# A change to a kernel

A Trainium2 kernel in Tile for eight cores. Each change is traced through the code before it is run; then its result is given, and at the end why.

## The inputs

From the reference program:

~~~python
D_MODEL = 1024
BATCH = 1
SEQ = 256
DEPTH = 2
GRID_W = 64
CTX_LEN = 256
EPS = 1e-6
ROPE_THETA = 10000.0
ROT_DIM = 32
Q_BLOCK = 128
DA_HEADS = 6
DA_DIM = ROT_DIM
DA_VDIM = 2 * DA_DIM
DA_W = DA_HEADS * DA_VDIM
MLA_HEADS = 6
MLA_Q_RANK = 256
MLA_KV_RANK = 128
MLA_NOPE = 64
MLA_ROPE = ROT_DIM
MLA_VDIM = 64
MLA_W = MLA_HEADS * MLA_VDIM
HG_HEADS = 4
HG_KDIM = 128
HG_VDIM = 64
HG_CHUNK = 64
HG_KW = HG_HEADS * HG_KDIM
HG_VW = HG_HEADS * HG_VDIM
FORGET_FLOOR = 1e-30
D_MIX = DA_W + MLA_W + HG_VW
D_IN = 3 * DA_W + MLA_Q_RANK + MLA_KV_RANK + MLA_ROPE + 3 * HG_KW + 2 * HG_VW
D_FF = 4 * D_MODEL
N_MOD = 6
kernel_name = 'hybrid_parallel_group_dit_block'
_drawn_inputs = setup_float32
def setup_float32(seed: int = 0) -> dict:
    key = jax.random.key(0)
    ks = jax.random.split(key, 24)
    f32 = jnp.float32
    def nrm(k, shape, scale):
        return jax.random.normal(k, shape, f32) * scale
    return {
        'x': nrm(ks[0], (BATCH, SEQ, D_MODEL), 1.0),
        'c': nrm(ks[1], (BATCH, D_MODEL), 1.0),
        'ctx': nrm(ks[2], (BATCH, CTX_LEN, D_MODEL), 1.0),
        'c_ctx': nrm(ks[3], (D_MODEL,), 1.0),
        'w_mod': nrm(ks[4], (DEPTH, D_MODEL, N_MOD * D_MODEL), 0.5 * D_MODEL ** -0.5),
        'b_mod': nrm(ks[5], (DEPTH, N_MOD * D_MODEL), 0.01),
        'g_mix': 1.0 + nrm(ks[6], (DEPTH, D_MODEL), 0.05),
        'g_mlp': 1.0 + nrm(ks[7], (DEPTH, D_MODEL), 0.05),
        'w_in': nrm(ks[8], (DEPTH, D_MODEL, D_IN), D_MODEL ** -0.5),
        'w_out': nrm(ks[9], (DEPTH, D_MIX, D_MODEL), D_MIX ** -0.5),
        'da_lambda': nrm(ks[10], (DEPTH, 4, DA_DIM), 0.1),
        'da_subln_g': 1.0 + nrm(ks[11], (DEPTH, DA_VDIM), 0.05),
        'mla_g_cq': 1.0 + nrm(ks[12], (DEPTH, MLA_Q_RANK), 0.05),
        'mla_g_ckv': 1.0 + nrm(ks[13], (DEPTH, MLA_KV_RANK), 0.05),
        'mla_w_uq': nrm(ks[14], (DEPTH, MLA_Q_RANK, MLA_HEADS * (MLA_NOPE + MLA_ROPE)), MLA_Q_RANK ** -0.5),
        'mla_w_ukv': nrm(ks[15], (DEPTH, MLA_KV_RANK, MLA_HEADS * (MLA_NOPE + MLA_VDIM)), MLA_KV_RANK ** -0.5),
        'hg_lower_bounds': 1.0 + nrm(ks[16], (2, DEPTH, HG_KW), 0.1),
        'hg_norm_g': 1.0 + nrm(ks[17], (DEPTH, HG_VDIM), 0.05),
        'w_ff1': nrm(ks[18], (DEPTH, D_MODEL, D_FF), D_MODEL ** -0.5),
        'w_ff2': nrm(ks[19], (DEPTH, D_FF, D_MODEL), D_FF ** -0.5),
        'g_final': 1.0 + nrm(ks[20], (D_MODEL,), 0.05),
    }
def setup_float32(seed=0):
    import zlib
    import numpy as np
    out = dict(_drawn_inputs(seed))
    spreads = {}
    factors = {'g_mix': 3.174,
     'da_lambda': 5.566,
     'da_subln_g': 5.664,
     'mla_g_cq': 8.0,
     'mla_g_ckv': 8.0,
     'hg_lower_bounds': 8.0,
     'hg_norm_g': 8.0}
    for name, (base, spread) in spreads.items():
        noise = np.random.default_rng([zlib.crc32(name.encode()), seed]).standard_normal(out[name].shape)
        drawn = base * np.exp(spread * noise) if base else spread * noise
        out[name] = jnp.asarray(drawn.astype(out[name].dtype))
    for name, factor in factors.items():
        out[name] = (out[name] * factor).astype(out[name].dtype)
    return out
def setup_inputs():
    return {k: jnp.asarray(v).astype(jnp.bfloat16) for k, v in setup_float32(0).items()}
~~~

## The kernel

This version passes the check below. Parts that the changes do not touch are left out, as marked.

~~~python
import math
import numpy as np
import ml_dtypes
from concourse import mybir, bass
AF = mybir.ActivationFunctionType
ALU = mybir.AluOpType
AX = mybir.AxisListType
BF = mybir.dt.bfloat16
HF = mybir.dt.float16
F32 = mybir.dt.float32
ALL = ("core_a", "core_b", "hbm")
GROUPS = [list(range(8))]
EPS = 1e-6
T = 32
LNF = math.log(1e-30)
LV = (1, 2, 4, 8, 16, 32, 64)
def input_shard_spec():
    return {
        "w_ff1": (None, None, ALL),
        "w_ff2": (None, ALL, None),
    }
def _const_tables():
# ... lines 23 to 25 left out
    def add(name, a):
        nonlocal n
        cols[name] = (n, n + a.shape[1])
        parts.append(a.astype(np.float32))
        n += a.shape[1]
# ... lines 31 to 54 left out
    for B in LV:
        j = np.arange(64)[None, :]
        b, i = j // B, j % B
        same = (s // (2 * B)) == b
# ... lines 59 to 62 left out
def _rope_tables():
    tok = np.arange(256)
    inv = (10000.0 ** (-np.arange(8, dtype=np.float32) / 8)).astype(np.float32)
    row = (tok // 64).astype(np.float32)
    col = (tok % 64).astype(np.float32)
    p = np.arange(128) % 32
    ax, f = p // 16, p % 8
    pos = np.where(ax[:, None] == 0, row[None, :], col[None, :]).astype(np.float32)
    ang = pos * inv[f][:, None]
    return np.concatenate([np.cos(ang), np.sin(ang)], axis=1).astype(np.float32)
def kernel(tc, ins, outs):
    nc = tc.nc
    from contextlib import ExitStack
    es = ExitStack()
    with es:
        W = es.enter_context(tc.sbuf_pool(name="w", bufs=1))
        WK = es.enter_context(tc.sbuf_pool(name="wk", bufs=2))
        PS = es.enter_context(tc.psum_pool(name="ps", bufs=3))
        PSH = es.enter_context(tc.psum_pool(name="psh", bufs=2))
        PSA = es.enter_context(tc.psum_pool(name="psa", bufs=1))
        K(nc, tc, ins, outs, W, WK, PS, PSH, PSA).run()
class K:
    def __init__(self, nc, tc, ins, outs, W, WK, PS, PSH, PSA):
        self.nc, self.tc, self.ins, self.out = nc, tc, ins, outs[0]
        self.W, self.WK, self.PS, self.PSH, self.PSA = W, WK, PS, PSH, PSA
    def mm(self, out, lhsT, rhs, start=False, stop=True):
        self.nc.tensor.matmul(out, lhsT=lhsT, rhs=rhs, start=start, stop=stop, skip_group_check=True)
    def zero(self, ps, n, p0=0, p1=128):
        self.mm(ps, self.zeros[:, 0:p1 - p0], self.zeros[:, 0:n], start=True)
    def ps(self, dt=F32, n=512):
        return self.PS.tile([128, n], dt, name="mm", tag="mm")
    def acc(self, kind):
        return self.PSA.tile([128, 512], F32, name="acc" + kind, tag="acc" + kind)
    def wk(self, shape, dt, name, bufs=None):
        return self.WK.tile(shape, dt, name=name, tag=name, **({"bufs": bufs} if bufs else {}))
    def bcast(self, dst, src, pattern_in, pattern_out, stream=None, kind="repeat"):
        with self.tc.collective(replica_groups=GROUPS, shared_outs=[dst], sems=1, stream=stream) as cc:
            inc = cc.remote_dma_broadcast_einops(dst, src, remote_sem=cc.sems[0], **{kind: pattern_in + " -> " + pattern_out})
            cc.wait_inc(cc.sems[0], inc, acquire=[dst])
    def ld(self, out, src, ax=None, n=1):
        if n == 1:
            return self.nc.sync.dma_start(out=out, in_=src)
        w = out.shape[ax] // n
        for i in range(n):
            c = (slice(None),) * ax + (slice(i * w, (i + 1) * w),)
            self.nc.sync.dma_start(out=out[c], in_=src[c])
    def load_first(self):
        nc, W, ins = self.nc, self.W, self.ins
        self.pid = pid = nc.sync.partition_id()
        tab, self.cc = _const_tables()
        self.identb = W.tile([128, 128], BF, name="identb")
        self.cin = W.tile([128, 8, 2], BF, name="cin")
# ... lines 115 to 118 left out
        self.xo = self.WK.tile([64, 1024], BF, name="xo", tag="hid", bufs=1)
# ... lines 120 to 123 left out
        self.gm = W.tile([128, 5, 8], BF, name="gm")
# ... lines 125 to 127 left out
        self.ctab = W.tile([128, tab.shape[1]], HF, name="ctab")
        self.ctab_d = nc.inline_tensor(tab, name="ctab_d")
        self.rope_d = nc.inline_tensor(_rope_tables(), name="rope_d")
        self.rope = W.tile([128, 512], F32, name="rope")
        self.ropeo = W.tile([32, 2, T], F32, name="ropeo")
    def load_gain(self, i, name, l=None):
        src = self.ins[name] if l is None else self.ins[name][l]
        self.ld(self.gm[:, i, :], src.rearrange("(k p) -> p k", p=128))
    def tl(self, l, name, shape, dt=BF):
        self.wl[l][name] = self.W.tile(shape, dt, name=f"{name}{l}")
        return self.wl[l][name]
    def load_mod(self, l, js):
        v = self.ins["w_mod"][l].rearrange("(p k) c -> p k c", p=128)
        if js[0] == 0:
            self.wmod[l] = self.WK.tile([128, 8, 6, 128], BF, name=f"wmod{l}", tag="wmod", bufs=1)
            self.bmod[l] = self.W.tile([128, 6], BF, name=f"bmod{l}")
        for j in js:
            c = bass.ds(self.pid * 128 + j * 1024, 128)
            self.ld(self.wmod[l][:, :, j, :], v[:, :, c], 1, 2)
            self.ld(self.bmod[l][:, j:j + 1], self.ins["b_mod"][l, c].rearrange("(p o) -> p o", o=1))
    def win(self, l):
        return self.ins["w_in"][l].rearrange("(k p) c -> p k c", p=128)
    def load_lat(self, l):
        ins = self.ins
        wlat = self.tl(l, "wlat", [128, 8, 416])
        self.ld(wlat, self.win(l)[:, :, 1152:1568], 1, 8)
        sv = self.tl(l, "sv", [128, 8])
        self.ld(sv[:, 0:2], ins["mla_g_cq"][l].rearrange("(k p) -> p k", p=128))
        self.ld(sv[:, 2:3], ins["mla_g_ckv"][l].rearrange("(k p) -> p k", p=128))
# ... lines 157 to 172 left out
        ins, v, pid, sv = self.ins, self.win(l), self.pid, self.wl[l]["sv"]
# ... lines 174 to 196 left out
    def load_layer_b(self, l):
        ins = self.ins
        d = self.wl[l]
        wo = d["wo"] = self.WK.tile([128, 8, 1024], BF, name=f"wo{l}", tag="wo", bufs=1)
        src = ins["w_out"][l]
# ... lines 202 to 206 left out
        w1 = d["w1"] = self.WK.tile([128, 8, 512], BF, name=f"w1{l}", tag="w1", bufs=1)
        self.ld(w1, ins["w_ff1"][l].rearrange("(k p) c -> p k c", p=128), 1, 8)
        w2 = d["w2"] = self.WK.tile([128, 4, 1024], BF, name=f"w2{l}", tag="w2", bufs=1)
        for i in range(2):
            c = slice(512 * i, 512 * i + 512)
            self.ld(w2[:, :, c], ins["w_ff2"][l].rearrange("(k p) c -> p k c", p=128)[:, :, c], 1, 4)
    def gate_loads(self, src):
        t = self.wk([1, 16], src.dtype, "junk", bufs=4)
        return self.nc.sync.dma_start(out=t[:, 0:src.shape[1]], in_=src)
    def setup(self):
        nc, W = self.nc, self.W
        nc.scalar.preload_act_table_set("natural_log_exp_and_others")
        self.zeros = W.tile([128, 512], BF, name="zeros")
        nc.vector.memset(self.zeros[:], 0.0)
        self.ones = W.tile([128, 128], BF, name="ones")
        nc.vector.memset(self.ones[:], 1.0)
        self.epsb = W.tile([128, 1], F32, name="epsb")
        nc.vector.memset(self.epsb[:], EPS)
        self.epsy = W.tile([128, 1], F32, name="epsy")
        nc.vector.memset(self.epsy[:], EPS / 4096)
        self.zb = W.tile([128, 1], F32, name="zb")
        nc.vector.memset(self.zb[:], 0.0)
        self.onerow = W.tile([128, 1], F32, name="onerow")
# ... lines 230 to 232 left out
        self.MA64, self.MA32 = ([W.tile([128, 256], HF, name=f"MA{B}_{g}") for g in range(2)] for B in (64, 32))
# ... lines 234 to 242 left out
        self.sc = W.tile([128, 8, 2], HF, name="sc")
        nc.vector.tensor_tensor(self.sc[:].rearrange("p k g -> p (k g)"), e[:], cin, ALU.mult)
        self.xT = [W.tile([128, 8, T], F32, name=f"xT{g}") for g in range(2)]
# ... lines 246 to 248 left out
        for g in range(2):
            nc.vector.tensor_copy(self.xT[g][:], pt[:, 0:512].rearrange("p (k g t) -> p g k t", k=8, g=2)[:, g])
    def tab(self, name):
        a, b = self.cc[name]
        return self.ctab[:, a:b]
    def warm(self, n):
        for _ in range(n):
            i = self.nc.tensor.matmul(self.bank[0:64, :], lhsT=self.zeros[:, 0:64], rhs=self.zeros[:], start=True, stop=True,
                                      skip_group_check=True)
            self.tc.keep_in_program_order(i)
    def mods(self, l, js):
        nc, W = self.nc, self.W
        n, j0 = len(js), js[0]
        if l == 0 and j0 == 0:
            self.warm(8)
        ps = self.ps()
        for i, j in enumerate(js):
            for k in range(8):
                self.mm(ps[:, 2 * i:2 * i + 2], self.wmod[l][:, k, j, :], self.sc[:, k, :], start=(k == 0))
        own = W.tile([128, n, 2], F32, name=f"modown{l}{j0}")
        nc.vector.tensor_tensor(own[:], ps[:, 0:2 * n].rearrange("p (i g) -> p i g", g=2),
                                self.bmod[l][:, j0:j0 + n].unsqueeze(2).to_broadcast([128, n, 2]), ALU.add)
        if l == 0 and j0 == 0:
            with self.tc.issue_after(self.gate_loads(own[0:1, :, :].rearrange("p i g -> p (i g)")).ins):
                self.load_qkv(0)
        m = W.tile([128, 8, n, 2], F32, name=f"mod{l}{j0}")
        self.bcast(m[:].rearrange("p r i g -> p r (i g)"), own[:].rearrange("p i g -> p (i g)"), "R p c", "S p R c", stream="m")
        yield 4.0
        for j in js:
            self.mod[l, j] = m[:, :, j - j0, :]
        for u, (jj, gi) in enumerate(((1, l), (4, 2 + l))):
            if jj in js:
                A = self.modA[l, u] = W.tile([128, 8, 2], F32, name=f"modA{l}{u}")
                nc.vector.scalar_tensor_tensor(A[:], self.mod[l, jj], 1.0,
                                               self.gm[:, gi, :].unsqueeze(2).to_broadcast([128, 8, 2]), ALU.add, ALU.mult)
        yield 0.3
        if 0 in js:
            yield ("set", f"mod{l}")
        if 5 in js:
            yield ("set", f"modb{l}")
    def layer_prep(self, l):
        nc, W = self.nc, self.W
        d = self.wl[l]
        li = 0.8 - 0.6 * math.exp(-0.3 * l)
        gf = d["gf"] = W.tile([128, 3], F32, name=f"gf{l}")
# ... lines 294 to 301 left out
        lb = d["lb"] = W.tile([128, 2], F32, name=f"lb{l}")
# ... lines 303 to 306 left out
        nl = d["nlam"] = W.tile([128, 1], F32, name=f"nlam{l}")
# ... lines 308 to 316 left out
        gv = d["gv"] = self.W.tile([128, 3], F32, name=f"gv{l}")
# ... lines 318 to 320 left out
    def key_up(self, l):
        nc, d = self.nc, self.wl[l]
        pt = self.ps(BF, 1024)
        for h in range(6):
            nc.tensor.transpose(pt[0:64, h * 128:(h + 1) * 128], d["wukv"][:, h * 128:h * 128 + 64], self.identb[:])
        wk = d["wukT"] = self.W.tile([64, 6, 128], BF, name=f"wukT{l}")
        nc.vector.tensor_copy(wk[:].rearrange("p h c -> p (h c)"), pt[0:64, 0:768])
    def norm(self, l, g, u):
        nc = self.nc
        x = self.xT[g]
        A, B = (lambda: self.modA[l, u][:, :, g].unsqueeze(2).to_broadcast([128, 8, T]),
# ... lines 332 to 350 left out
        h = self.W.tile([128, 8, T], BF, name=f"h{l}{g}{u}")[:] if u else self.hh[l][:, g]
        nc.vector.tensor_tensor(h, xa[:], B(), ALU.add)
        yield 0.8
        return h
    def recip(self, out, src):
        self.nc.scalar.activation(out, src, AF.Ln)
        self.nc.scalar.activation(out, out, AF.Exp, scale=-1.0)
    def rstd(self, src, scale, shape, name, eps=None):
        nc = self.nc
        r = self.wk(shape, F32, name)
        p = shape[0]
        nc.scalar.activation(r[:], src, AF.Ln, bias=(eps or self.epsb)[0:p, :], scale=scale)
        nc.scalar.activation(r[:], r[:], AF.Exp, scale=-0.5)
        return r
    def latents(self, l, gs, h, need_q):
        nc, d = self.nc, self.wl[l]
        G = len(gs)
# ... lines 368 to 380 left out
        ls = self.W.tile([128, 4, n], F32, name="ls" + tag)
# ... lines 382 to 394 left out
        lat = self.W.tile([128, 2, G, T], HF, name="lat" + tag)
# ... lines 396 to 405 left out
        latg = self.W.tile([128, 2, G, 8, T], HF, name="latg" + tag)
# ... lines 407 to 415 left out
    def ckt_of(self, l, g):
        nc = self.nc
        yield 3.0
        ckt = self.W.tile([128, 2, 128], HF, name=f"ckt{l}{g}")
        pt = self.ps(HF, 1024)
        for j in range(2):
            nc.tensor.transpose(pt[:, j * 128:(j + 1) * 128], self.latg[l, g][:, 0, 4 * j:4 * j + 4, :].rearrange("p r t -> p (r t)"), self.ident)
        nc.vector.tensor_copy(ckt[:].rearrange("p j c -> p (j c)"), pt[:, 0:256])
        self.ckt[l, g] = ckt
        yield ("set", f"lat{l}{g}")
    def queries(self, l, gs, ls, r):
        nc, d = self.nc, self.wl[l]
        G = len(gs)
        n = G * T
        tag = f"{l}{gs[0]}"
        cqn = self.W.tile([128, 2, n], HF, name="cqn" + tag)
# ... lines 432 to 438 left out
        qn = self.W.tile([64, 6 * n], HF, name="qn" + tag)
# ... lines 440 to 445 left out
        for i, g in enumerate(gs):
            qr = self.qr[l, g] = self.W.tile([33, 192], HF, name=f"qr{l}{g}")
# ... lines 448 to 460 left out
        qa = self.W.tile([128, G, 192], HF, name="qa" + tag)
        nc.scalar.copy(qa[:].rearrange("p g (h t) -> p g h t", t=T), pa[:, 0:6 * n].rearrange("p (h g t) -> p g h t", g=G, t=T))
        yield 0.6
        for i, g in enumerate(gs):
            self.qa[l, g] = qa[:, i, :]
            yield ("set", f"q{l}{g}")
    def rope_small(self, dst, src, nh):
        nc = self.nc
        b = self.wk([32, 192], HF, "rsb")[:, 0:nh * T]
# ... lines 470 to 480 left out
    def gate(self, l, gs, h):
        nc, d = self.nc, self.wl[l]
        yield 11.0 if l == 0 else 1.0
        G = len(gs)
# ... lines 485 to 498 left out
        sg = self.W.tile([128, 4, G, T], F32, name=f"sg{l}{gs[0]}")
# ... lines 500 to 505 left out
    def proj(self, l, g, hT, need_q):
        nc, d = self.nc, self.wl[l]
        rhs = lambda k: hT[:, k, :]
        P = {}
# ... lines 510 to 515 left out
        nc.vector.tensor_scalar(f[64:128, :], pz[64:128, 0:256][:, ::-1], LNF, None, ALU.max)
        if need_q:
            pq = self.ps()
            for k in range(8):
                self.mm(pq[0:64, 0:256], d["wQ"][:, k, :], rhs(k), start=(k == 0))
        yield 0.7
        nc.scalar.activation(f[:], f[:], AF.Exp, scale=-1.0)
        nc.scalar.activation(f[:], f[:], AF.Ln, bias=1.0)
        nc.scalar.activation(f[:], f[:], AF.Exp, scale=-1.0)
        if need_q:
            qs = self.wk([128, 256], HF, "qs")
            nc.scalar.copy(qs[0:64, :], pq[0:64, 0:256])
            nc.scalar.copy(qs[64:128, :], pq[0:64, 0:256][:, ::-1])
        yield 1.0
        if l:
            nc.vector.tensor_scalar(f[:], f[:], d["lb"][:, 1:2], d["lb"][:, 0:1], ALU.mult, ALU.add)
        nc.vector.tensor_scalar(f[:], f[:], 1e-30, None, ALU.max)
        KF = self.W.tile([128, 256], HF, name=f"KF{l}{g}")
        nc.vector.tensor_scalar(KF[:], f[:], -1.0, 1.0, ALU.mult, ALU.add)
        P["f"], P["KF"] = f, KF
        yield 0.6
        if need_q:
            QG = self.W.tile([128, 2, 256], HF, name=f"QG{l}{g}")
            nc.gpsimd.memset(QG[:], 0.0)
            for dd in range(2):
                rr = slice(64 * dd, 64 * dd + 64)
                (nc.vector if dd else nc.gpsimd).tensor_tensor(QG[rr, dd, :], qs[rr, :], f[rr, :], ALU.mult)
            kb = self.wk([64, 256], HF, "kb")
            nc.scalar.copy(kb[:], KF[64:128, ::-1])
            yield 0.4
            nc.vector.tensor_tensor(kb[:], kb[:], KF[0:64, :], ALU.add)
            P["qs"], P["kb"], P["QG"] = qs, kb, QG
        yield ("spawn", self.proj_a(l, g, hT, need_q))
        Va = self.W.tile([128, 2, 128], HF, name=f"Va{l}{g}")
        hV = self.W.tile([128, 2, 64], HF, name=f"hV{l}{g}")
        nc.gpsimd.memset(Va[:, :, 64:128], 64.0)
        pv = self.ps()
        for j in range(2):
            for k in range(8):
                self.mm(pv[:, j * 128:(j + 1) * 128], hT[:, k, 128 * j:128 * j + 128], d["wV"][:, k, :], start=(k == 0))
        pvv = pv[:, 0:256].rearrange("p (j c) -> p j c", j=2)
        nc.scalar.copy(Va[:, :, 0:64], pvv[:, :, 0:64])
        nc.vector.tensor_copy(hV[:], pvv[:, :, 64:128])
        self.Va[l, g] = Va
        yield ("set", f"kv{l}{g}")
        yield 2.0
        hVr = self.W.tile([128, 2, 64], HF, name=f"hVr{l}{g}")
        pv = self.ps()
# ... lines 564 to 566 left out
        self.hV[l, g], self.hVr[l, g] = hV, hVr
# ... lines 568 to 570 left out
    def proj_a(self, l, g, hT, need_q):
# ... lines 572 to 576 left out
        Kt = self.W.tile([128, 256], HF, name=f"Kt{l}{g}")
        Qt = self.W.tile([128, 256], HF, name=f"Qt{l}{g}")
# ... lines 579 to 588 left out
        for i, nm, t in rows:
            self.mm(p2[:, i * 256:(i + 1) * 256], self.tab("sel" + nm), a[:], start=True, stop=(g == 0))
            if g == 1:
                self.mm(p2[:, i * 256:(i + 1) * 256], self.tab("rot" + nm), b[:])
        for i, nm, t in rows:
            nc.scalar.activation(t[0:97, :], p2[0:97, i * 256:(i + 1) * 256], AF.Identity,
                                 bias=(self.onerow if nm == "k" else self.zb)[0:97, :])
        self.Kt[l, g], self.Qt[l, g] = Kt, Qt
        yield 1.2
        yield ("set", f"k{l}{g}")
        if g:
            self.load_more(l)
    def hg(self, l, g, P, need_q):
        nc = self.nc
        if g and l == 0:
            yield 2.5
        KF, Tt = P["KF"], P["f"]
        hV, hVr = self.hV[l, g], self.hVr[l, g]
        if l and not g:
            yield ("wait", "hn11")
        Ts = [Tt]
        for B in LV:
            nb = 128 // B
            tv = Ts[-1][:, 0:2 * nb].rearrange("p (b h) -> p b h", h=2)
            Tn = self.wk([128, nb], F32, f"T{B}")
            nc.gpsimd.tensor_tensor(Tn[:], tv[:, :, 0], tv[:, :, 1], ALU.mult)
            Ts.append(Tn)
        if need_q:
            QG = P["QG"]
            o = self.bank[64:128, 256 * g:256 * g + 256]
            if g == l:
                self.zero(self.bank[64:128, :], 512, 64, 128)
            ph = self.hgp()
            for j in range(2):
                self.mm(ph[:, j * 128:(j + 1) * 128], P["kb"][:, j * 128:(j + 1) * 128], P["qs"][0:64, j * 128:(j + 1) * 128], start=True)
            MA = self.wk([128, 256], HF, "MA", bufs=3)
            nc.vector.tensor_tensor(MA[:].rearrange("p (j c) -> p j c", j=2), ph[:, 0:256].rearrange("p (j c) -> p j c", j=2),
                                    self.ident.unsqueeze(1).to_broadcast([128, 2, 128]), ALU.mult)
            def diag(MA=MA):
                for j in range(2):
                    self.mm(o[:, j * 128:(j + 1) * 128], hV[:, j, :], MA[:, j * 128:(j + 1) * 128])
            after = diag
            yield 0.4
        for u, B in enumerate(LV + (128,)):
            nb = 128 // B
            tv = Ts[u][:, 0:2 * nb].rearrange("p (b h) -> p b h", h=2)
            v = lambda ap, B=B: ap.rearrange("p (b h i) -> p b h i", h=2, i=B)
            if need_q:
                ph = self.hgp()
                MA = self.wk([128, 256], HF, "MA", bufs=3)
                if B < 128:
                    for j in range(2):
                        c = slice(j * 128, (j + 1) * 128)
                        self.mm(ph[:, c].rearrange("p (d b i) -> p d b i", d=2, i=B), KF[:, c],
                                QG[:, :, c].rearrange("p d (b h i) -> p d b h i", h=2, i=B)[:, :, :, 1, :], start=True)
                else:
                    self.mm(ph[:, 0:256].rearrange("p (d c) -> p d c", d=2), KF[:, 0:128], QG[:, :, 128:256], start=True)
            kv = v(KF[:])[:, :, 0, :]
            if g == 0 or B < 128:
                (nc.vector if need_q else nc.gpsimd).tensor_tensor(kv, kv, tv[:, :, 1:2].to_broadcast([128, nb, B]), ALU.mult)
            if need_q and (g == 1 or B < 128):
                for dd in range(2):
                    rr = slice(64 * dd, 64 * dd + 64)
                    qv = v(QG[rr, dd, :])[:, :, 1, :]
                    (nc.vector if dd else nc.gpsimd).tensor_tensor(qv, qv, tv[rr, :, 0:1].to_broadcast([64, nb, B]), ALU.mult)
            if need_q:
                if B == 64:
                    MA = self.MA64[g]
                    nc.scalar.copy(MA[0:64, :], ph[0:64, 0:256])
                elif B == 32:
                    MA = self.MA32[g]
                    for b in range(2):
                        w = lambda ap: ap[64 * b:64 * b + 32, 0:256].rearrange("p (d c) -> p d c", c=64)[:, :, 32 * b:32 * b + 32]
                        nc.scalar.copy(w(MA), w(ph))
                elif B < 128:
                    mk = self.tab("m%d" % B).unsqueeze(1).to_broadcast([128, 4, 64])
                    nc.vector.tensor_tensor(MA[:].rearrange("p (d c) -> p d c", c=64),
                                            ph[:, 0:256].rearrange("p (d c) -> p d c", c=64), mk, ALU.mult)
                else:
                    nc.scalar.copy(MA[:], ph[:, 0:256])
                after()
                def after(MA=MA, B=B, v=v):
                    if B == 128:
                        self.mm(o[:, 128:256], hV[:, 0, :], MA[:, 0:128])
                        self.mm(o[:, 0:128], hVr[:, 0, :], MA[:, 128:256][:, ::-1])
                        return
                    bi = lambda ap: ap.rearrange("p (b i) -> p b i", i=B)
                    for j in range(2):
                        m = lambda x, d: MA[:, x * 128 + d * 64:x * 128 + d * 64 + 64]
                        oo = v(o[:, j * 128:(j + 1) * 128])
                        self.mm(oo[:, :, 1, :], hV[:, j, :], bi(m(j, 0)))
                        self.mm(oo[:, :, 0, :], hVr[:, 1 - j, :], bi(m(1 - j, 1))[:, ::-1, ::-1])
                yield 0.85
            else:
                yield 0.4
        if need_q:
            after()
        if g == 0:
            self.KFc[l] = KF
            yield ("set", f"kfc{l}")
        else:
            yield ("wait", f"kfc{l}")
            KFc = self.KFc[l]
            MX = self.wk([128, 2, 512], HF, "MX", bufs=1)
            for j in range(2):
                ph = self.hgp()
                self.mm(ph[:], KFc[:, j * 128:(j + 1) * 128], QG[:].rearrange("p d c -> p (d c)"), start=True)
                (nc.vector.tensor_copy if j else nc.scalar.copy)(MX[:, j, :], ph[:])
            yield 0.8
            for j in range(2):
                self.mm(o[:, 0:256], self.hV[l, 0][:, j, :], MX[:, j, 0:256])
                self.mm(o[:, 0:256], self.hVr[l, 0][:, j, :], MX[:, j, 256:512][:, ::-1])
        if need_q:
            yield 0.4
            nc.scalar.activation(self.ys[l, g][64:128, :], o[:, 0:256], AF.Copy, scale=1.0 / 64)
            yield 0.4
            yield ("set", f"hg{l}{g}")
    def hgp(self):
        return self.PSH.tile([128, 512], F32, name="hgp", tag="hgp")
    def da(self, l, g):
        nc, d, ys = self.nc, self.wl[l], self.ys[l, g]
        yield ("wait", f"kv{l}0")
        yield ("wait", f"k{l}0")
        yield ("wait", f"k{l}{g}")
        if g and l == 0:
            yield 2.0
        kgs = (0,) if g == 0 else (0, 1)
        nk = 256 * len(kgs)
        Q = self.Qt[l, g]
        nm = self.wk([128, 4], BF, "nm")
        for qt in range(2):
            for c in range(2):
                ps = self.ps()
                for i, kg in enumerate(kgs):
                    self.mm(ps[:, i * 256:(i + 1) * 256], Q[64 * c:64 * c + 32, qt * 128:(qt + 1) * 128],
                            self.Kt[l, kg][64 * c:64 * c + 32, :], start=True)
                u = c * 2 + qt
                nc.vector.tensor_reduce(nm[:, u:u + 1], ps[:, 0:nk], AX.X, ALU.max, negate=True)
                yield 0.45
        pm = self.ps()
        for c in range(2):
            for qt in range(2):
                u = c * 2 + qt
                self.mm(pm[32 + 64 * c:33 + 64 * c, qt * 128:(qt + 1) * 128], nm[:, u:u + 1], self.ident, start=True)
        for c in range(2):
            r = slice(32 + 64 * c, 33 + 64 * c)
            nc.scalar.activation(Q[r, :], pm[r, 0:256], AF.Copy, scale=1.0 / 64)
        yield 0.8
        if g and l == 0:
            yield ("wait", "da00")
        OT = self.acc("d")
        self.zero(OT[:], 512)
        pend = None
        for kg in kgs:
            for c in range(2):
                ps = self.ps()
                r = slice(64 * c, 64 * c + 33)
                for kt in range(2):
                    self.mm(ps[:, kt * 256:(kt + 1) * 256], self.Kt[l, kg][r, kt * 128:(kt + 1) * 128], Q[r, :], start=True)
                pt = self.wk([128, 512], HF, "pt", bufs=3)
                nc.scalar.activation(pt[:], ps[:], AF.Exp, scale=32 ** -0.5)
                if pend:
                    pend()
                def pend(c=c, kg=kg, pt=pt):
                    for kt in range(2):
                        self.mm(OT[:, c * 256:(c + 1) * 256], self.Va[l, kg][:, kt, :], pt[:, kt * 256:(kt + 1) * 256])
                yield 0.7
        pend()
        yield 0.4
        rl = self.wk([64, 512], F32, "rl", bufs=1)
        self.recip(rl[:], OT[64:128, :])
        yield 1.2
        t0 = self.wk([64, 256], F32, "dt0", bufs=1)
        t1 = self.wk([64, 256], F32, "dt1", bufs=1)
        nc.vector.tensor_tensor(t0[:], OT[0:64, 0:256], rl[:, 0:256], ALU.mult)
        nc.vector.scalar_tensor_tensor(t1[:], OT[0:64, 256:512], d["nlam"][0:64, :], rl[:, 256:512], ALU.mult, ALU.mult)
        nc.vector.tensor_tensor(ys[0:64, :], t0[:], t1[:], ALU.add)
        yield 1.1
        yield ("set", f"da{l}{g}")
    def mla(self, l, g):
# ... lines 769 to 794 left out
        OL = self.acc("m")
# ... lines 796 to 811 left out
        on = self.wk([128, 192], HF, "mon")
# ... lines 813 to 819 left out
        Y = self.Y[l, g]
# ... lines 821 to 823 left out
    def outproj(self, l, g, yr):
        nc, d = self.nc, self.wl[l]
        Y = self.Y[l, g]
# ... lines 827 to 856 left out
    def resid(self, l, g, po, j, d0=0, d1=8):
        nc = self.nc
        c = slice(d0, d1)
        t = self.wk([128, 8, T], F32, "rt", bufs=1)
        nc.vector.tensor_tensor(t[:, c], po[:, 0:(d1 - d0) * T].rearrange("p (d t) -> p d t", t=T),
                                self.mod[l, j][:, c, g].unsqueeze(2).to_broadcast([128, d1 - d0, T]), ALU.mult)
        nc.vector.tensor_tensor(self.xT[g][:, c], self.xT[g][:, c], t[:, c], ALU.add)
    def mlp(self, l, g):
        nc, d = self.nc, self.wl[l]
        h = yield from self.norm(l, g, 1)
        hT = self.gather_h(l, g, h, 1)
        yield ("set", f"hm{l}{g}")
        if l:
            self.warm(14)
        yield 3.4
        if g and l == 0:
            yield ("wait", "mm00")
        hid = self.wk([128, 4, 256], BF, "hid", bufs=1)
# ... lines 875 to 881 left out
            nc.vector.tensor_tensor(hid[:, f, :], rl[:], ps[:, 0:256], ALU.mult)
        rcs = []
        for hf in range(2):
            sd = self.WK.tile([128, 8, 4, T], HF, name=f"sd{l}{g}{hf}", tag=f"sd{hf}", bufs=2)
            pss = [self.ps() for _ in range(2)]
            if hf == 0:
                for ps in pss:
                    self.zero(ps, 512)
            for fs in ((0, 1, 2), (3,)) if hf == 0 else ((0, 1, 2, 3),):
                for q, ps in enumerate(pss):
                    for i in range(2):
                        dd = hf * 4 + q * 2 + i
                        for f in fs:
                            self.mm(ps[:, i * 256:(i + 1) * 256], d["w2"][:, f, dd * 128:(dd + 1) * 128], hid[:, f, :], start=(hf == 1 and f == 0))
            yield 1.8
            for q, ps in enumerate(pss):
                src = ps[:].rearrange("p (i s t) -> p s i t", i=2, t=T)
                dst = sd[:, :, 2 * q:2 * q + 2, :]
                if q:
                    nc.scalar.copy(dst, src)
                else:
                    nc.vector.tensor_copy(dst, src)
            rc = self.WK.tile([128, 8, 4 * T], HF, name=f"rc{l}{g}{hf}", tag=f"rc{hf}", bufs=2)
            self.bcast(rc[:], sd[:].rearrange("p s d t -> p s (d t)"), "R p S c", "S p R c", stream=f"r{g}{hf}", kind="rearrange")
            rcs.append(rc)
            yield 0.1
        yield ("set", f"mm{l}{g}")
        if l:
            self.warm(3)
        yield 2.0
        for hf, rc in enumerate(rcs):
            po = self.ps()
            for r in range(8):
                self.mm(po[:, 0:128], self.ident, rc[:, r, :], start=(r == 0))
            if l and hf == 0:
                self.warm(3)
            yield 0.6
            self.resid(l, g, po, 5, 4 * hf, 4 * hf + 4)
            yield 0.6
    def gather_h(self, l, g, h, u):
        hT = self.WK.tile([128, 8, 8 * T], BF if u else HF, name=f"hT{l}{g}{u}", tag="hT", bufs=3)
        self.bcast(hT[:].rearrange("p k (r t) -> p k r t", t=T), h, "R p k t", "S p k R t", stream=f"g{g}")
        return hT
    def stream(self, g):
        for l in range(2):
            need = not (l == 1 and g == 0)
            if l:
                yield ("wait", f"mod{l}")
            h = yield from self.norm(l, g, 0)
            if g and l == 0:
                with self.tc.issue_after(self.gate_loads(h[0:1, 0, 0:16]).ins):
                    self.load_rest(0)
                    self.load_mod(0, range(2, 6))
            hT = self.gather_h(l, g, h, 0)
            if l == 0 and g:
                yield ("spawn", self.latents(l, (0, 1), self.hh[l], True))
                yield ("spawn", self.gate(l, (0, 1), self.hh[l]))
            elif l:
                if g == 0:
                    yield ("wait", "mm01")
                else:
                    yield ("set", "hn11")
                yield ("spawn", self.latents(l, (g,), self.hh[l][:, g:g + 1], need))
                if need:
                    yield ("spawn", self.gate(l, (g,), self.hh[l][:, g:g + 1]))
            yield 3.6 + (2.4 if g and l == 0 else 0.0)
            if l and g:
                self.warm(4)
            P = yield from self.proj(l, g, hT, need)
            if not need:
                yield from self.hg(l, g, P, need)
                return
            self.ys[l, g] = self.W.tile([128, 256], HF, name=f"ys{l}{g}")
            self.Y[l, g] = self.W.tile([128, 8, T], HF, name=f"Y{l}{g}")
            yield ("spawn", self.hg(l, g, P, need))
            yield ("spawn", self.da(l, g))
            yield ("spawn", self.mla(l, g))
            yield ("wait", f"hg{l}{g}")
            yield ("wait", f"da{l}{g}")
            yr = self.W.tile([128, 8, T], HF, name=f"yr{l}{g}")
            self.bcast(yr[:], self.ys[l, g][:].rearrange("p (s t) -> p s t", t=T), "R p S t", "S p R t", stream=f"y{g}", kind="rearrange")
            yield 2.3
            yield ("wait", f"mla{l}{g}")
            yield ("wait", f"modb{l}")
            yield ("wait", f"gate{l}{g}")
            yield from self.outproj(l, g, yr)
            yield ("set", f"op{l}{g}")
            yield from self.mlp(l, g)
        self.final()
    def load_more(self, l):
        with self.tc.issue_after(self.gate_loads(self.Kt[l, 1][0:1, 0:16]).ins):
            self.load_layer_b(l)
            if l == 0:
                self.load_mod(1, range(6))
                self.load_lat(1)
                self.load_qkv(1)
                self.load_rest(1)
    def late_mods(self):
        yield ("wait", "hg_in")
        yield 3.0
        yield from self.mods(0, range(2, 6))
    def second(self):
        yield ("wait", "hm01")
        yield 2.0
        yield from self.mods(1, range(6))
    def prep(self, l):
        if l:
            yield ("wait", "mm00")
            yield 0.5
        else:
            yield 5.8
        yield from self.layer_prep(l)
        if l:
            yield ("wait", "mm01")
            self.key_up(l)
    @staticmethod
    def run_all(gens):
        act = [[0.0, i, g] for i, g in enumerate(gens)]
        n, done, blocked = len(act), {}, {}
        while act:
            cur = min(act, key=lambda a: (a[0], a[1]))
            try:
                v = next(cur[2])
            except StopIteration:
                act.remove(cur)
                continue
            if not isinstance(v, tuple):
                cur[0] += v
            elif v[0] == "spawn":
                act.append([cur[0], n, v[1]])
                n += 1
            elif v[0] == "set":
                done[v[1]] = cur[0]
                for b in blocked.pop(v[1], []):
                    b[0] = max(b[0], cur[0])
                    act.append(b)
            elif v[1] in done:
                cur[0] = max(cur[0], done[v[1]])
            else:
                act.remove(cur)
                blocked.setdefault(v[1], []).append(cur)
        assert not blocked, blocked.keys()
    def final(self):
# ... lines 1025 to 1039 left out
        orow = self.WK.tile([T, 1024], BF, name="orow", tag="hid", bufs=1)
        for i in range(2):
            nc.vector.tensor_copy(orow[:, 512 * i:512 * i + 256], pt[0:T, 512 * i:512 * i + 256])
            nc.scalar.copy(orow[:, 512 * i + 256:512 * i + 512], pt[0:T, 512 * i + 256:512 * i + 512])
        of = self.WK.tile([128, 8, 1024], BF, name="of", tag="wo", bufs=1)[0:T]
        dst = self.out[0].rearrange("(r t) c -> t r c", t=T)
        for i in range(2):
            c = slice(512 * i, 512 * i + 512)
            self.bcast(of[:, :, c], orow[:, c], "R t c", "S t R c", stream=f"out{i}")
            nc.sync.dma_start(out=dst[:, :, c], in_=of[:, :, c])
    def run(self):
        self.latg, self.ckt, self.qa, self.qr, self.sg, self.Kt, self.Qt = ({} for _ in range(7))
        self.Va, self.hV, self.hVr, self.Y, self.ys, self.KFc = ({} for _ in range(6))
        self.mod, self.modA = {}, {}
        self.bank = self.acc("h")
        self.hh = [self.W.tile([128, 2, 8, T], HF, name=f"hh{l}") for l in range(2)]
        E = mybir.EngineType
        with self.tc.manual_schedule(engines={E.DVE}):
            self.setup()
            self.run_all([self.mods(0, (0, 1)), self.stream(0), self.stream(1), self.late_mods(), self.prep(0), self.second(), self.prep(1)])
~~~

## The check

Each version is built for the chip and then run in the instruction-level simulator with its race detector on. The run must end, and the outputs must be finite and agree with the reference within bounds. A version can fail by a data race, a semaphore race, a deadlock, NaN or inf, wrong values, a read of memory that it has not written, or a refusal by the build. The simulator fills memory that was never written with NaN and refuses most reads of bytes that still belong to an earlier tile. Tile gives a tile its slot at its first write; tiles of one tag take their slots in the order in which the code first writes them, while other ready work may be reordered; a deadlock over slots is found when the kernel is built. The race detector takes semaphore waits and drains, with what follows from them, as order. Queue order serves between TensorE's matmuls and transposes, except in the row-tile case below; on another engine it does not order a compute instruction's write after an earlier compute instruction's read, whatever the distance. It also counts as data races, when nothing orders them, two engines on one PSUM bank and 32-partition quadrant, reads included; two matmuls from different row tiles of one tiling mode into one bank and quadrant; and two Pool instructions in which different Q7 cores both read or both write the same 16 partitions, the cores being counted from each operand's start partition. A wait on an engine's compute instruction covers its earlier compute instructions. Most reads of SBUF or PSUM bytes last written under another tensor's name are refused, padding included.

## Change 1, to the kernel above

~~~diff
--- before.py
+++ after.py
@@ -81,6 +81,8 @@
         PSH = es.enter_context(tc.psum_pool(name="psh", bufs=2))
         PSA = es.enter_context(tc.psum_pool(name="psa", bufs=1))
         K(nc, tc, ins, outs, W, WK, PS, PSH, PSA).run()
+def v2(ap, B):
+    return ap.rearrange("p (b i) -> p b i", i=B)
 class K:
     def __init__(self, nc, tc, ins, outs, W, WK, PS, PSH, PSA):
         self.nc, self.tc, self.ins, self.out = nc, tc, ins, outs[0]
@@ -530,16 +532,13 @@
         if l:
             nc.vector.tensor_scalar(f[:], f[:], d["lb"][:, 1:2], d["lb"][:, 0:1], ALU.mult, ALU.add)
         nc.vector.tensor_scalar(f[:], f[:], 1e-30, None, ALU.max)
-        KF = self.W.tile([128, 256], HF, name=f"KF{l}{g}")
+        KF = self.wk([128, 256], HF, f"KF{g}", bufs=3)
         nc.vector.tensor_scalar(KF[:], f[:], -1.0, 1.0, ALU.mult, ALU.add)
         P["f"], P["KF"] = f, KF
         yield 0.6
         if need_q:
-            QG = self.W.tile([128, 2, 256], HF, name=f"QG{l}{g}")
-            nc.gpsimd.memset(QG[:], 0.0)
-            for dd in range(2):
-                rr = slice(64 * dd, 64 * dd + 64)
-                (nc.vector if dd else nc.gpsimd).tensor_tensor(QG[rr, dd, :], qs[rr, :], f[rr, :], ALU.mult)
+            QG = self.wk([128, 256], HF, f"QG{g}", bufs=3)
+            nc.vector.tensor_tensor(QG[:], qs[:], f[:], ALU.mult)
             kb = self.wk([64, 256], HF, "kb")
             nc.scalar.copy(kb[:], KF[64:128, ::-1])
             yield 0.4
@@ -606,13 +605,43 @@
         hV, hVr = self.hV[l, g], self.hVr[l, g]
         if l and not g:
             yield ("wait", "hn11")
-        Ts = [Tt]
-        for B in LV:
+        TT = self.wk([128, 256, 3], F32, "TT", bufs=2)
+        Ts, n = [], 0
+        for B in LV + (128,):
+            Ts.append(TT[:, n:n + 128 // B, :])
+            n += 128 // B
+        nc.gpsimd.memset(TT[:, :, 1:2], 1.0)
+        nc.gpsimd.tensor_copy(Ts[0][:, :, 2::-2], Tt[:].rearrange("p (b h) -> p b h", h=2))
+        def down(u):
+            pv = lambda i: Ts[u][:, :, i].rearrange("p (b h) -> p b h", h=2)
+            nc.gpsimd.tensor_tensor(Ts[u + 1][:, :, 2::-2], pv(2), pv(0), ALU.mult)
+        def scale(eng, u, src, x, tag, last):
+            B = (LV + (128,))[u]
             nb = 128 // B
-            tv = Ts[-1][:, 0:2 * nb].rearrange("p (b h) -> p b h", h=2)
-            Tn = self.wk([128, nb], F32, f"T{B}")
-            nc.gpsimd.tensor_tensor(Tn[:], tv[:, :, 0], tv[:, :, 1], ALU.mult)
-            Ts.append(Tn)
+            if last:
+                dst = self.W.tile([128, 256], HF, name=f"{tag}c{l}")
+            else:
+                dst = self.wk([128, 256], HF, tag, bufs=3)
+            v = lambda ap: ap.rearrange("p (b h i) -> p b h i", h=2, i=B)
+            eng.tensor_tensor(v(dst[:]), v(src[:]), Ts[u][:, :, x:x + 2].unsqueeze(3).to_broadcast([128, nb, 2, B]), ALU.mult)
+            return dst
+        if not need_q:
+            for u, B in enumerate(LV + (128,)):
+                nb = 128 // B
+                if B < 128:
+                    down(u)
+                kv = KF[:].rearrange("p (b h i) -> p b h i", h=2, i=B)[:, :, 0, :]
+                if B == 128:
+                    dst = self.W.tile([128, 256], HF, name=f"KF0c{l}")
+                    nc.gpsimd.tensor_copy(dst[:, 128:256], KF[:, 128:256])
+                    kd = dst[:].rearrange("p (b h i) -> p b h i", h=2, i=B)[:, :, 0, :]
+                else:
+                    kd = kv
+                nc.gpsimd.tensor_tensor(kd, kv, Ts[u][:, :, 0:1].to_broadcast([128, nb, B]), ALU.mult)
+                yield 0.4
+            self.KFc[l] = dst
+            yield ("set", f"kfc{l}")
+            return
         if need_q:
             QG = P["QG"]
             o = self.bank[64:128, 256 * g:256 * g + 256]
@@ -629,62 +658,60 @@
                     self.mm(o[:, j * 128:(j + 1) * 128], hV[:, j, :], MA[:, j * 128:(j + 1) * 128])
             after = diag
             yield 0.4
+        KFs, QGs = [KF], [QG]
+        def advance(u):
+            B = (LV + (128,))[u]
+            if B < 128:
+                down(u)
+            if g == 0 or B < 128:
+                KFs.append(scale(nc.vector, u, KFs[-1], 0, f"KF{g}", B == 128))
+            if g == 1 or B < 128:
+                QGs.append(scale(nc.gpsimd, u, QGs[-1], 1, f"QG{g}", False))
+        advance(0)
         for u, B in enumerate(LV + (128,)):
-            nb = 128 // B
-            tv = Ts[u][:, 0:2 * nb].rearrange("p (b h) -> p b h", h=2)
             v = lambda ap, B=B: ap.rearrange("p (b h i) -> p b h i", h=2, i=B)
-            if need_q:
-                ph = self.hgp()
-                MA = self.wk([128, 256], HF, "MA", bufs=3)
+            ph = self.hgp()
+            MA = self.wk([128, 256], HF, "MA", bufs=3)
+            for dd in range(2):
+                rr = slice(64 * dd, 64 * dd + 64)
                 if B < 128:
                     for j in range(2):
                         c = slice(j * 128, (j + 1) * 128)
-                        self.mm(ph[:, c].rearrange("p (d b i) -> p d b i", d=2, i=B), KF[:, c],
-                                QG[:, :, c].rearrange("p d (b h i) -> p d b h i", h=2, i=B)[:, :, :, 1, :], start=True)
+                        self.mm(v2(ph[:, j * 128 + dd * 64:j * 128 + dd * 64 + 64], B), KFs[u][rr, c], v(QGs[u][rr, c])[:, :, 1, :], start=True)
                 else:
-                    self.mm(ph[:, 0:256].rearrange("p (d c) -> p d c", d=2), KF[:, 0:128], QG[:, :, 128:256], start=True)
-            kv = v(KF[:])[:, :, 0, :]
-            if g == 0 or B < 128:
-                (nc.vector if need_q else nc.gpsimd).tensor_tensor(kv, kv, tv[:, :, 1:2].to_broadcast([128, nb, B]), ALU.mult)
-            if need_q and (g == 1 or B < 128):
-                for dd in range(2):
-                    rr = slice(64 * dd, 64 * dd + 64)
-                    qv = v(QG[rr, dd, :])[:, :, 1, :]
-                    (nc.vector if dd else nc.gpsimd).tensor_tensor(qv, qv, tv[rr, :, 0:1].to_broadcast([64, nb, B]), ALU.mult)
-            if need_q:
-                if B == 64:
-                    MA = self.MA64[g]
-                    nc.scalar.copy(MA[0:64, :], ph[0:64, 0:256])
-                elif B == 32:
-                    MA = self.MA32[g]
-                    for b in range(2):
-                        w = lambda ap: ap[64 * b:64 * b + 32, 0:256].rearrange("p (d c) -> p d c", c=64)[:, :, 32 * b:32 * b + 32]
-                        nc.scalar.copy(w(MA), w(ph))
-                elif B < 128:
-                    mk = self.tab("m%d" % B).unsqueeze(1).to_broadcast([128, 4, 64])
-                    nc.vector.tensor_tensor(MA[:].rearrange("p (d c) -> p d c", c=64),
-                                            ph[:, 0:256].rearrange("p (d c) -> p d c", c=64), mk, ALU.mult)
-                else:
-                    nc.scalar.copy(MA[:], ph[:, 0:256])
-                after()
-                def after(MA=MA, B=B, v=v):
-                    if B == 128:
-                        self.mm(o[:, 128:256], hV[:, 0, :], MA[:, 0:128])
-                        self.mm(o[:, 0:128], hVr[:, 0, :], MA[:, 128:256][:, ::-1])
-                        return
-                    bi = lambda ap: ap.rearrange("p (b i) -> p b i", i=B)
-                    for j in range(2):
-                        m = lambda x, d: MA[:, x * 128 + d * 64:x * 128 + d * 64 + 64]
-                        oo = v(o[:, j * 128:(j + 1) * 128])
-                        self.mm(oo[:, :, 1, :], hV[:, j, :], bi(m(j, 0)))
-                        self.mm(oo[:, :, 0, :], hVr[:, 1 - j, :], bi(m(1 - j, 1))[:, ::-1, ::-1])
-                yield 0.85
+                    self.mm(ph[:, dd * 128:(dd + 1) * 128], KFs[u][rr, 0:128], QGs[u][rr, 128:256], start=True)
+            if B < 128:
+                advance(u + 1)
+            if B == 64:
+                MA = self.MA64[g]
+                nc.scalar.copy(MA[0:64, :], ph[0:64, 0:256])
+            elif B == 32:
+                MA = self.MA32[g]
+                for b in range(2):
+                    w = lambda ap: ap[64 * b:64 * b + 32, 0:256].rearrange("p (d c) -> p d c", c=64)[:, :, 32 * b:32 * b + 32]
+                    nc.scalar.copy(w(MA), w(ph))
+            elif B < 128:
+                mk = self.tab("m%d" % B).unsqueeze(1).to_broadcast([128, 4, 64])
+                nc.vector.tensor_tensor(MA[:].rearrange("p (d c) -> p d c", c=64),
+                                        ph[:, 0:256].rearrange("p (d c) -> p d c", c=64), mk, ALU.mult)
             else:
-                yield 0.4
-        if need_q:
+                nc.scalar.copy(MA[:], ph[:, 0:256])
             after()
+            def after(MA=MA, B=B, v=v):
+                if B == 128:
+                    self.mm(o[:, 128:256], hV[:, 0, :], MA[:, 0:128])
+                    self.mm(o[:, 0:128], hVr[:, 0, :], MA[:, 128:256][:, ::-1])
+                    return
+                bi = lambda ap: ap.rearrange("p (b i) -> p b i", i=B)
+                for j in range(2):
+                    m = lambda x, d: MA[:, x * 128 + d * 64:x * 128 + d * 64 + 64]
+                    oo = v(o[:, j * 128:(j + 1) * 128])
+                    self.mm(oo[:, :, 1, :], hV[:, j, :], bi(m(j, 0)))
+                    self.mm(oo[:, :, 0, :], hVr[:, 1 - j, :], bi(m(1 - j, 1))[:, ::-1, ::-1])
+            yield 0.85
+        after()
         if g == 0:
-            self.KFc[l] = KF
+            self.KFc[l] = KFs[-1]
             yield ("set", f"kfc{l}")
         else:
             yield ("wait", f"kfc{l}")
@@ -692,7 +719,9 @@
             MX = self.wk([128, 2, 512], HF, "MX", bufs=1)
             for j in range(2):
                 ph = self.hgp()
-                self.mm(ph[:], KFc[:, j * 128:(j + 1) * 128], QG[:].rearrange("p d c -> p (d c)"), start=True)
+                for dd in range(2):
+                    rr = slice(64 * dd, 64 * dd + 64)
+                    self.mm(ph[:, dd * 256:(dd + 1) * 256], KFc[rr, j * 128:(j + 1) * 128], QGs[-1][rr, :], start=True)
                 (nc.vector.tensor_copy if j else nc.scalar.copy)(MX[:, j, :], ph[:])
             yield 0.8
             for j in range(2):
@@ -882,7 +911,7 @@
             nc.vector.tensor_tensor(hid[:, f, :], rl[:], ps[:, 0:256], ALU.mult)
         rcs = []
         for hf in range(2):
-            sd = self.WK.tile([128, 8, 4, T], HF, name=f"sd{l}{g}{hf}", tag=f"sd{hf}", bufs=2)
+            sd = self.WK.tile([128, 8, 4, T], HF, name=f"sd{l}{g}{hf}", tag=f"sd{hf}", bufs=1)
             pss = [self.ps() for _ in range(2)]
             if hf == 0:
                 for ps in pss:
@@ -901,7 +930,7 @@
                     nc.scalar.copy(dst, src)
                 else:
                     nc.vector.tensor_copy(dst, src)
-            rc = self.WK.tile([128, 8, 4 * T], HF, name=f"rc{l}{g}{hf}", tag=f"rc{hf}", bufs=2)
+            rc = self.WK.tile([128, 8, 4 * T], HF, name=f"rc{l}{g}{hf}", tag=f"rc{hf}", bufs=1 + hf)
             self.bcast(rc[:], sd[:].rearrange("p s d t -> p s (d t)"), "R p S c", "S p R c", stream=f"r{g}{hf}", kind="rearrange")
             rcs.append(rc)
             yield 0.1
~~~

### Trace

1. The hunks in order.
 - `v2` is a module function that splits columns into (b, i).
 - `proj`: `KF` moves from a per-(l,g) `W` tile to tag `KF{g}`, bufs 3. `QG` goes from [128,2,256], zero-filled, to [128,256] under `QG{g}`, bufs 3, and the Pool memset goes away.
 - `hg` head: the `T{B}` tiles become one `TT` [128,256,3] F32, with `down` and `scale`. The `not need_q` path becomes its own loop.
 - `hg` body: `advance` makes new `KFs`/`QGs` tiles per level. The score matmuls are split by `dd` into partitions 0:64 and 64:128 and write one `ph` bank.
 - End of `hg`: `KFc` is `KFs[-1]`, and the `MX` matmul is split by `dd` too.
 - `mlp`: `sd` bufs 2 to 1, and `rc` bufs 2 to `1 + hf`.

2. `QG` in `proj`. `nc.vector.tensor_tensor(QG[:], qs[:], f[:], ALU.mult)` covers 128 partitions. `qs` is written on 0:64 and 64:128 by the two scalar copies, so every byte has a writer. The old zero half served a K=128 product that kept the directions apart; now K=64 slices do that. The values agree: direction dd occupies the same rows as before.

3. `TT` bounds. The loop over `LV + (128,)` takes 128+64+32+16+8+4+2+1 = 255 of 256 entries. The memset writes slot 1 of all 256. `Ts[0][:, :, 2::-2]` names slots 2 then 0, so h=0 goes to slot 2 and h=1 to slot 0. `down(0)` views 128 entries as (64,2), multiplies slot 2 by slot 0, and puts the (64,2) result in slots 2,0 of `Ts[1]`. `down(6)` views 2 entries as (1,2) and fills `Ts[7]`. Entry 255 has slots 0 and 2 unwritten, but no `Ts[u]` contains it, so NaN cannot come from there.

4. Does `scale` choose the right factors? With x=0 the pair is (slot 0, slot 1) = (T of h=1, 1.0): the h=0 half of KF is multiplied by T of h=1, as `tv[:, :, 1:2]` did. With x=1 the pair is (1.0, T of h=0): only the h=1 half of QG is multiplied, as before. First trip u=0: view (128/1=128, 2, 1). Middle u=3, B=8: (16,2,8). Last u=7: (1,2,128). All cover 256 columns. The values hold.

5. List indices. `advance(0)` runs before the loop, and trip u with B<128 calls `advance(u + 1)`, ending with `advance(7)`. Trip u reads `KFs[u]` and `QGs[u]`, u=0..7. Both lists hold at least 8 entries then. For g=0 `KFs[8]` is the `W` tile `KF0c{l}`; for g=1 `QGs[8]` exists. The reads in the `MX` part find what they need.

6. Rotation of three slots. `KFs[u+2]`, made in trip u, can coexist with `KFs[u]` and `KFs[u+1]`; the tile three later takes the slot of one whose last matmul is already emitted. The early readers, `kb` from `KF` and `diag`, also precede that reuse. `KFc` lies in `W` and outlives the rotation. The `not need_q` branch copies columns 128:256 into the carry tile and writes 0:128 by the product, so all 256 columns have a writer.

7. Pool operands. `down`, the copies and QG's `scale` are SBUF only and start at partition 0, so core k stays on its own 16 partitions; the dependency through `TT` between consecutive Pool instructions does not cross cores. VectorE reads `TT` under Tile's semaphores.

8. Score matmul shapes. At u=0, j=0, dd=0: lhsT `KFs[0][0:64, 0:128]`, rhs `v(QGs[0][0:64, 0:128])[:, :, 1, :]` with 64×1 columns, out `ph[:, 0:64]` viewed (64,1). At B=64 the view is (1,64). At B=128 the output is `ph[:, 0:128]`. Together the writes fill `ph[:, 0:256]`. `start=True` clears bits over the bank, but no group accumulates, so the numbers survive.

9. Row tiles of those matmuls. With dd=0, K is 64 from partition 0; with dd=1, K is 64 from partition 64. The Trainium skill's TensorE page says the tile's row is set by where `lhsT`/`rhs` start in SBUF, so these are two row tiles of one tiling mode. Each output is `ph[:, ...]` with M=128: all four quadrants of one bank, since `hgp` returns one [128,512] F32 tile of 2 KiB. Does anything order them? On trip 0 the issue order is (dd0,j0), (dd0,j1), (dd1,j0), (dd1,j1). No read of `ph` by another engine falls between (dd0,j1) and (dd1,j0); the first is the masked multiply after all four. Operands for both halves come from the same full-height `KF` and `QG` writes, so no later operand wait on another engine, itself waiting on the first matmul, separates them.

10. Could disjoint columns excuse it? The Trainium skill's PSUM page states that different row tiles may not access one bank at the same time, that software must synchronize them, and that such writes raise the collision even in one bank × quadrant; the granularity is not the column. Queue order serves TensorE pairs except across row tiles, and Tile gives two TensorE instructions queue order only. So the pair on `ph` has no order that counts. It recurs on trips 1 to 7 and in `MX`: `ph[:, 0:256]` from rows 0:64, then `ph[:, 256:512]` from rows 64:128.

11. Contrast in the unchanged code: `da` uses `Q[64 * c:64 * c + 32, ...]` with c 0 and 1, but takes a fresh `self.ps()` for each (qt, c), so each bank holds one row tile between evacuations. The old score matmuls used all 128 partitions of `KF`, and `P["kb"]` only partitions 0:64. The clash is introduced by this diff.

12. Space, in bytes per partition. Added: KF tags 6×512=3072, QG tags 3072, `TT` 6144, carry tiles 1024; total 13312. Removed: KF 2048, QG 3×1024=3072, `T{B}` 254×4×2=2032, sd 2×2048=4096, rc0 2048; total 13296. Growth is 16 bytes before padding, so a space refusal is not indicated.

13. `sd` and `rc0` with one slot. Stream 1 waits on `mm00`, then fills `hid` and spends 1.8 before it emits its first `rc0`; stream 0 emits its reads of the old `rc0` at 2.0 after `mm00`. The order depends on yields in left-out lines of `mlp`, so a slot cycle cannot be shown.

14. Weighing: the arithmetic, indices, rotation and Pool accesses close. The cross-row-tile pair of step 9 is met on the first need_q trip of `hg` on every schedule; the `rc0` question is only possible. The forecast is a data race on the `ph` bank.

Verdict before the run: it fails with a data race (chance of passing: 8 in 100).

### Result

The version failed with a data race.

~~~text
concourse.bass_interp.WorkerRaceCondition: Worker process crashed during simulation: 1 (exit code 1), 2 (exit code 1), 3 (exit code 1), 4 (exit code 1), 5 (exit code 1), 6 (exit code 1), 7 (exit code 1), 8 (exit code 1)
Worker 1 raised bass_rust.PsumBankConflict: PSUM bank conflict (core 0): PE WRITE(hgp_657) and the earlier PE WRITE(hgp_657) both use PSUM bank 4, partitions 0-31, and nothing orders them: the earlier instruction is PE instruction #390 and engine PE is only synchronized with PE instructions through #334. PSUM collision: two Tensor Engine matmuls from different row tiles (stationary operands at SBUF partitions 0 and 64, tiling mode 64x128) write the same PSUM bank quadrant (partitions 0-127 and 0-127) without ordering. The PE array runs different row tiles of one tiling mode concurrently; on tr [cut]
Prior Instruction I-660 :  PE Matmult out=[dt.float32@hgp_657_set+128:[[512, 128], [1, 64]]] in=[dt.float16@QG0_501_set+129:[[256, 64], [2, 64]], dt.float16@KF0_499_set+128:[[256, 64], [1, 128]]] start_tensor_calc=True stop_tensor_calc=True tile_size=(64, 128) tile_position=(0, 0) ldweights=False  layer=timed_kernel
Current Instruction I-661 :  PE Matmult out=[dt.float32@hgp_657_set+64:[[512, 128], [1, 64]]] in=[dt.float16@QG0_501_set+16385:[[256, 64], [2, 64]], dt.float16@KF0_499_set+16384:[[256, 64], [1, 128]]] start_tensor_calc=True stop_tensor_calc=True tile_size=(64, 128) tile_position=(64, 0) ldweights=False  layer=timed_kernel
Prior Instruction Traceback:
File "kernel.py", line 83, in kernel
K(nc, tc, ins, outs, W, WK, PS, PSH, PSA).run()
File "kernel.py", line 1088, in run
self.run_all([self.mods(0, (0, 1)), self.stream(0), self.stream(1), self.late_mods(), self.prep(0), self.second(), self.prep(1)])
File "kernel.py", line 1033, in run_all
v = next
~~~

## Trying a fix

Steps 9 and 10 found it: I-660 (`tile_position=(0, 0)`) and I-661 (`tile_position=(64, 0)`), both 64x128, write `hgp_657` in bank 4, and PE is synchronized only through #334, not #390. Each `dd` needs its own PSUM tile, at all levels and in `MX`.

~~~diff
--- before.py
+++ after.py
@@ -671,7 +671,9 @@
         for u, B in enumerate(LV + (128,)):
             v = lambda ap, B=B: ap.rearrange("p (b h i) -> p b h i", h=2, i=B)
-            ph = self.hgp()
+            phs = [self.hgp() for _ in range(2)]
             MA = self.wk([128, 256], HF, "MA", bufs=3)
+            s = lambda ap, dd: ap.rearrange("p (j d c) -> p j d c", d=2, c=64)[:, :, dd, :]
             for dd in range(2):
+                ph = phs[dd]
                 rr = slice(64 * dd, 64 * dd + 64)
                 if B < 128:
@@ -685,16 +687,20 @@
             if B == 64:
                 MA = self.MA64[g]
-                nc.scalar.copy(MA[0:64, :], ph[0:64, 0:256])
+                for dd in range(2):
+                    nc.scalar.copy(s(MA[0:64, :], dd), s(phs[dd][0:64, 0:256], dd))
             elif B == 32:
                 MA = self.MA32[g]
                 for b in range(2):
-                    w = lambda ap: ap[64 * b:64 * b + 32, 0:256].rearrange("p (d c) -> p d c", c=64)[:, :, 32 * b:32 * b + 32]
-                    nc.scalar.copy(w(MA), w(ph))
+                    for dd in range(2):
+                        w = lambda ap: s(ap[64 * b:64 * b + 32, 0:256], dd)[:, :, 32 * b:32 * b + 32]
+                        nc.scalar.copy(w(MA), w(phs[dd]))
             elif B < 128:
-                mk = self.tab("m%d" % B).unsqueeze(1).to_broadcast([128, 4, 64])
-                nc.vector.tensor_tensor(MA[:].rearrange("p (d c) -> p d c", c=64),
-                                        ph[:, 0:256].rearrange("p (d c) -> p d c", c=64), mk, ALU.mult)
+                mk = self.tab("m%d" % B).unsqueeze(1).to_broadcast([128, 2, 64])
+                for dd in range(2):
+                    nc.vector.tensor_tensor(s(MA[:], dd), s(phs[dd][:, 0:256], dd), mk, ALU.mult)
             else:
-                nc.scalar.copy(MA[:], ph[:, 0:256])
+                for dd in range(2):
+                    c = slice(dd * 128, (dd + 1) * 128)
+                    nc.scalar.copy(MA[:, c], phs[dd][:, c])
             after()
             def after(MA=MA, B=B, v=v):
@@ -719,9 +725,9 @@
             MX = self.wk([128, 2, 512], HF, "MX", bufs=1)
             for j in range(2):
-                ph = self.hgp()
                 for dd in range(2):
+                    ph = self.hgp()
                     rr = slice(64 * dd, 64 * dd + 64)
-                    self.mm(ph[:, dd * 256:(dd + 1) * 256], KFc[rr, j * 128:(j + 1) * 128], QGs[-1][rr, :], start=True)
-                (nc.vector.tensor_copy if j else nc.scalar.copy)(MX[:, j, :], ph[:])
+                    self.mm(ph[:, 0:256], KFc[rr, j * 128:(j + 1) * 128], QGs[-1][rr, :], start=True)
+                    (nc.vector.tensor_copy if j else nc.scalar.copy)(MX[:, j, dd * 256:(dd + 1) * 256], ph[:, 0:256])
             yield 0.8
             for j in range(2):
~~~

Both row tiles now write separate live `hgp` tiles. A reused slot waits for its evacuation, itself after the matmuls, so row tiles alternating on a slot are ordered. The two `psh` slots suffice: no `yield` parts a pair's writes from its reads. PSUM stays at eight banks and SBUF is unchanged. The split copies keep every column's place in `MA` and `MX`. The remaining risk is a hidden fault of the single-slot `sd` and `rc0`. Chance of passing: 82 in 100.

The patched version passed the check.

The run confirms separate PSUM tiles as the cure, though the patched version was not run on a chip. "Each `dd` needs its own PSUM tile" is too strict: a wait between the halves would also serve. A level's pair now fills both `hgp` slots, so the next level's score matmuls wait for their evacuation; the split also adds evacuation instructions. The single-slot `sd` and `rc0` passed along with the rest and were never tested alone.

## Why change 1 failed

Two row tiles of one tiling mode must not write one bank and quadrant without synchronization between them, as the message and the Trainium skill's PSUM page say. The old products contracted over all 128 partitions of `KF`, with `QG` zero-padded, so a single row tile wrote each bank. The fault is real on a chip: the page measured error 1004 at 4 or more columns per matmul and silently wrong sums at 1-2; these outputs have at least 64.

The trace in hindsight. The forecast was right. Step 9 decided it, down to the neighbouring pair (dd0,j1), (dd1,j0), and step 10 rightly dismissed the disjoint columns.

Step 6 wrongly counts `diag` among the early readers of the rotated tiles: it reads `hV` and `MA`, not `KF` or `QG`. Its conclusion does not depend on this.

Step 13 left the `sd`/`rc0` doubt open, resting on left-out `mlp` lines. A deadlock over slots is found when the kernel is built; change 1 had already reached the simulator, so the single slots build, and the patched version kept them and passed.

To carry over. When a full-height matmul is split into partition halves, check that the halves, now different row tiles, do not write one PSUM bank and quadrant, or are separated by a wait or an explicit drain; disjoint columns of one bank and quadrant are not enough.
